# A change to a kernel

A Trainium2 kernel in Tile. Each change is traced through the code before it is run; then its result is given, and at the end why.

## The inputs

From the reference program:

~~~python
D_MODEL = 1024
BATCH = 1
SEQ = 512
DEPTH = 2
N_META = 16
CONV_GROUPS = 8
CONV_GROUP_DIM = 64
D_CONV = CONV_GROUPS * CONV_GROUP_DIM
CONV_WIDTH = 3
MLA_HEADS = 8
QK_NOPE = 64
QK_ROPE = 32
V_HEAD = 64
Q_LORA = 256
KV_LORA = 128
D_MLA = MLA_HEADS * V_HEAD
ROPE_BASE = 10000.0
Q_BLOCK = 128
NEG_INF = -1e30
D_FF = 2816
N_BRANCH = 2
ALPHA = (2 * DEPTH) ** 0.25
BETA = (8 * DEPTH) ** -0.25
LN_EPS = 1e-5
RMS_EPS = 1e-6
IN_SPLITS = (D_CONV, D_CONV, D_CONV, Q_LORA, KV_LORA, QK_ROPE, D_MODEL, D_MODEL)
D_IN = sum(IN_SPLITS)
kernel_name = 'hybrid_shortconv_mla_macaron_deepnorm'
_drawn_inputs = setup_inputs
def setup_inputs(seed: int = 0) -> dict:
    key = jax.random.key(seed)
    ks = jax.random.split(key, 18)
    L = DEPTH
    def dense(k, shape, scale=1.0):
        return jax.random.normal(k, shape, jnp.float32) * (scale * shape[-2] ** -0.5)
    def near_one(k, shape):
        return 1.0 + 0.02 * jax.random.normal(k, shape, jnp.float32)
    def small(k, shape):
        return 0.02 * jax.random.normal(k, shape, jnp.float32)
    return {
        'x': jax.random.normal(ks[0], (BATCH, SEQ, D_MODEL), jnp.float32),
        'meta_tokens': jax.random.normal(ks[1], (N_META, D_MODEL), jnp.float32),
        'ffn1_w_up': dense(ks[2], (L, D_MODEL, 2 * D_FF)),
        'ffn1_w_down': dense(ks[3], (L, D_FF, D_MODEL), BETA),
        'mix_w_in': dense(ks[4], (L, D_MODEL, D_IN)),
        'mix_b_gate': small(ks[5], (L, N_BRANCH, D_MODEL)),
        'conv_w': dense(ks[6], (L, CONV_WIDTH, D_CONV)),
        'q_norm_g': near_one(ks[7], (L, Q_LORA)),
        'w_uq': dense(ks[8], (L, Q_LORA, MLA_HEADS * (QK_NOPE + QK_ROPE))),
        'kv_norm_g': near_one(ks[9], (L, KV_LORA)),
        'w_ukv': dense(ks[10], (L, KV_LORA, MLA_HEADS * (QK_NOPE + V_HEAD))),
        'w_br_conv': dense(ks[11], (L, D_CONV, D_MODEL)),
        'w_br_mla': dense(ks[12], (L, D_MLA, D_MODEL)),
        'w_o': dense(ks[13], (L, D_MODEL, D_MODEL), BETA),
        'ffn2_w_up': dense(ks[14], (L, D_MODEL, 2 * D_FF)),
        'ffn2_w_down': dense(ks[15], (L, D_FF, D_MODEL), BETA),
        'ln_g': near_one(ks[16], (L, 3, D_MODEL)),
        'ln_b': small(ks[17], (L, 3, D_MODEL)),
    }
def setup_inputs(seed=0):
    import zlib
    import numpy as np
    out = dict(_drawn_inputs(seed))
    spreads = {}
    factors = {'meta_tokens': 2.675, 'mix_b_gate': 8.0, 'q_norm_g': 8.0, 'kv_norm_g': 8.0}
    for name, (base, spread) in spreads.items():
        noise = np.random.default_rng([zlib.crc32(name.encode()), seed]).standard_normal(out[name].shape)
        drawn = base * np.exp(spread * noise) if base else spread * noise
        out[name] = __import__('jax').numpy.asarray(drawn.astype(out[name].dtype))
    for name, factor in factors.items():
        out[name] = (out[name] * factor).astype(out[name].dtype)
    return out
~~~

## The kernel

This version passes the check below. Parts that the changes do not touch are left out, as marked.

~~~python
# ... lines 1 to 4 stand in the diff
from concourse import mybir
from concourse.masks import make_identity
from concourse._compat import with_exitstack
F32 = mybir.dt.float32
F32R = mybir.dt.float32r
BF16 = mybir.dt.bfloat16
I32 = mybir.dt.int32
AF = mybir.ActivationFunctionType
ALU = mybir.AluOpType
AX = mybir.AxisListType
P = 128
D = 1024
KD = D // P
KH = KD // 2
SEQ = 512
META = 16
T = SEQ + META
DEPTH = 2
D_FF = 2816
# ... lines 24 to 27 left out
ALPHA2 = 2.0 * (2 * DEPTH) ** 0.25
LN_EPS4 = 4.0 * 1e-5
RMS_EPS = 1e-6
# ... lines 31 to 41 stand in the diff
def trunk(ctx: ExitStack, tc: tile.TileContext, x, meta, f1_up, f1_dn, w_in, b_gate, conv_w, qn_g, w_uq,
          kvn_g, w_ukv, w_bc, w_bm, w_o, f2_up, f2_dn, ln_g, ln_b, rope, out):
    nc = tc.nc
    V, S, G, PE = nc.vector, nc.scalar, nc.gpsimd, nc.tensor
    const = ctx.enter_context(tc.tile_pool(name="const", bufs=1))
# ... lines 47 to 57 stand in the diff
        S.copy(hi, src)
        V.tensor_tensor(lo, src, hi.bitcast(F32), op=ALU.subtract)
    def mm3(ps, lhs, rhs, first, last, more=False):
        PE.matmul(ps, lhsT=lhs[0], rhs=rhs[0], start=first, stop=False, skip_group_check=more)
        PE.matmul(ps, lhsT=lhs[0], rhs=rhs[1], start=False, stop=False, skip_group_check=more)
        PE.matmul(ps, lhsT=lhs[1], rhs=rhs[0], start=False, stop=last, skip_group_check=more)
    def raw_tile(pool=rawp):
        return pool.tile([P, 1024], F32, name="raw")
# ... lines 66 to 68 left out
    def load(src, kc, cols, pool=rawp):
        raw = raw_tile(pool)[:, :kc * cols].rearrange("p (k c) -> p k c", c=cols)
        nc.sync.dma_start(raw, src.rearrange("(k p) c -> p k c", p=P))
        return raw
    def operand(raw, pool=wp):
# ... lines 74 to 81 stand in the diff
    make_identity(nc, idb)
    ones = const.tile([P, P], F32, name="ones")
    G.memset(ones, 1.0 / D)
    strip = const.tile([P, 256], BF16, name="strip")
    G.memset(strip, 0.0)
    G.affine_select(out=strip, in_=strip, pattern=[[1, 256]], compare_op=ALU.is_ge, fill=NEG, base=-P,
                    channel_multiplier=-1)
    strip2 = const.tile([P, 256], BF16, name="strip2")
    G.memset(strip2, 0.0)
    G.affine_select(out=strip2, in_=strip2, pattern=[[-1, 256]], compare_op=ALU.is_ge, fill=NEG, base=0,
                    channel_multiplier=1)
    lastm = const.tile([P, 16], BF16, name="lastm")
    G.memset(lastm, 0.0)
    G.affine_select(out=lastm, in_=lastm, pattern=[[1, 16]], compare_op=ALU.is_ge, fill=NEG, base=112,
                    channel_multiplier=-1)
    G.affine_select(out=lastm, in_=lastm, pattern=[[0, 16]], compare_op=ALU.is_ge, fill=NEG, base=-112,
# ... lines 98 to 150 stand in the diff
                PE.matmul(ps[0:n, at + 2 * i:at + 2 * i + 2], lhsT=a[:, i * n:(i + 1) * n], rhs=ones[:, 0:2],
                          start=j == 0, stop=j == len(parts) - 1)
        return ps[0:n, at:at + 2 * nt].rearrange("p (i c) -> p i c", c=2)[:, :, 0]
    def spread(c, n, nt, act, ps):
        ps = ps[:, :n * nt]
        for i in range(nt):
            dg = tmp(n)[0:n]
            if act:
                S.activation(dg, idf[0:n, 0:n], AF.Copy, scale=c[:, i:i + 1])
            else:
                V.tensor_scalar(dg, idf[0:n, 0:n], c[:, i:i + 1], None, op0=ALU.mult)
            PE.matmul(ps[:, i * n:(i + 1) * n], lhsT=ones[0:n, :], rhs=dg, start=True, stop=True)
        return ps
    def rsqrt(v, n, nt, by=float(D)):
        y, t, u = small(n, nt), small(n, nt), small(n, nt)
        V.tensor_scalar(y.bitcast(I32), v.bitcast(I32), 1, None, op0=ALU.logical_shift_right)
        V.tensor_scalar(y.bitcast(I32), y.bitcast(I32), -1.0, float(0x5f3759df), op0=ALU.mult, op1=ALU.add)
        V.tensor_tensor(t, y, y, op=ALU.mult)
        V.scalar_tensor_tensor(t, t, -0.5, v, op0=ALU.mult, op1=ALU.mult)
        V.scalar_tensor_tensor(y, t, 1.5, y, op0=ALU.add, op1=ALU.mult)
        V.tensor_tensor(t, y, y, op=ALU.mult)
        V.scalar_tensor_tensor(t, t, 0.375, v, op0=ALU.mult, op1=ALU.mult)
        V.scalar_tensor_tensor(u, t, -1.25, t, op0=ALU.add, op1=ALU.mult)
        V.tensor_scalar(u, u, by / 0.375, 1.875 * by, op0=ALU.mult, op1=ALU.add)
        V.tensor_tensor(y, u, y, op=ALU.mult)
        return y
# ... lines 177 to 186 stand in the diff
            rm = r[:, m, q0:q0 + w]
            sq = tmp(w)
# ... lines 189 to 228 stand in the diff
        return rm
    def project(ps, u, nk, rhs, q0, w):
        for k in range(nk):
            mm3(ps, (u[0][:, k, :], u[1][:, k, :]), (rhs[0][:, k, q0:q0 + w], rhs[1][:, k, q0:q0 + w]),
                k == 0, k == nk - 1)
    def combos(hv, th, tl):
# ... lines 235 to 267 stand in the diff
        g1, u2, u1, g2 = [load(w_up[k * 512:(k + 1) * 512, c:c + 256], KH, 256, pool)
                          for k, c, pool in ((0, f * P, rawp), (1, D_FF + f * P, fp), (0, D_FF + f * P, rawp),
                                             (1, f * P, rawp))]
        x1a, x2a, x2b = [[t[:, k0:k0 + KH, q:q + w] for t in (xh, xl)] for k0, q in ((0, qa), (KH, qa), (KH, qb))]
        t1, t2, t3, nt4 = [[t[:, i, :, :w] for t in (th, tl)] for i in range(4)]
        def product(ps, u, xs, first):
            for j in range(2):
# ... lines 275 to 283 stand in the diff
        s1 = raw_tile(fp).rearrange("p (k c) -> p k c", c=256)
        V.tensor_tensor(s1, u1, u2, op=ALU.add)
        V.tensor_tensor(u1, g1, u1, op=ALU.subtract)
        V.tensor_tensor(g1, s1, g1, op=ALU.subtract)
# ... lines 288 to 295 stand in the diff
            S.activation(sg[j], pa[j], AF.Silu)
        product(pb, operand(u1), t3, False)
        for j in range(2):
            V.tensor_tensor(u3s[j], pb[j], m1[j], op=ALU.add)
# ... lines 300 to 311 stand in the diff
            S.activation(u2s[j], u2s[j], AF.Silu)
            V.tensor_tensor(u2s[j], u2s[j], u3s[j], op=ALU.mult)
            split(hh[:, qb:qb + w], hl[:, qb:qb + w], u2s[j])
        return hs
# ... lines 316 to 367 stand in the diff
            n = len(hs)
# ... lines 369 to 404 stand in the diff
                if ci == 0 and mp == 0 and part == 0:
                    for i in range(4):
                        t0 = META + i * P
                        for half in range(2):
                            ps = psum2()
                            for kk in range(4):
                                k = half * 4 + kk
                                xf = tmp(P)
                                V.tensor_tensor(xf, xh[:, k, t0:t0 + P].bitcast(F32),
# ... lines 414 to 439 stand in the diff
                V.bn_aggr(mv, state[i])
                v, nb = small(P, 1), small(P, 1)
                V.tensor_scalar(v, mv[:, 1:2], LN_EPS4, None, op0=ALU.add)
                y = rsqrt(v, P, 1, 1.0)
                V.tensor_scalar(nb, mv[:, 0:1], y, -1.0, op0=ALU.mult, op1=ALU.mult)
                for c in range(2):
                    cs = slice(c * 512, (c + 1) * 512)
                    rc = rt[:, i, cs]
                    S.activation(rc, rc, AF.Identity, scale=y, bias=nb)
# ... lines 449 to 466 stand in the diff
            for q0, w in hv:
                ps = ps_of()[:, :w]
# ... lines 469 to 475 stand in the diff
        for d0, d1, s0 in ((0, 64, 0), (64, 80, 112), (80, 96, 96), (96, 128, 96)):
            split(ukr[0][:, :, d0:d1], ukr[1][:, :, d0:d1], raw[:, :, s0:s0 + d1 - d0])
# ... lines 478 to 501 stand in the diff
            for i in (1, 2):
                V.scalar_tensor_tensor(cs[:, s0:T], u[:, s0 + i:T + i], cw[i], cs[:, s0:T], op0=ALU.mult,
                                       op1=ALU.add)
# ... lines 505 to 510 left out
        kt = [[ap.tile([P, T], F32R, name=f"kt{i}{j}") for j in range(2)] for i in range(2)]
        zt = [ap.tile([P, 5, P], BF16, name="zt0")] * 2
        for i in range(2):
# ... lines 514 to 575 stand in the diff
    def heads_in(l, hv, wi, ap, ckn, cqn, kt, zt, ym, conv):
        qt = [[ap.tile([P, T], F32R, name=f"qt{i}{j}") for j in range(2)] for i in range(2)]
        for i in range(2):
# ... lines 579 to 711 left out
        for pr in range(4):
# ... lines 713 to 718 left out
                maxima(b)
            pys = [scores(b, vals, pr) for b in range(2)]
            normal(pr, pys)
# ... lines 722 to 728 stand in the diff
            tb = {}
            def hold(m, q0, w):
                tb[m, q0] = tmp(w)
                return tb[m, q0]
            gate(l, hv, wi, 1, m2, hold, psum)
            for i, (wbr, y) in enumerate(((w_bc, yc), (w_bm, ym))):
                ub = operand(load(wbr[l][:, m2 * P:(m2 + 2) * P], 4, 256))
                for j in range(2):
                    m = m2 + j
                    for q0, w in hv:
                        ps = psum()[:, :w]
                        project(ps, [t[:, :, j * P:(j + 1) * P] for t in ub], 4, y, q0, w)
                        th = r[:, m, q0:q0 + w] if i == 0 else tb[m, q0]
                        V.scalar_tensor_tensor(th, th, 1.0, ps, op0=ALU.add, op1=ALU.mult)
# ... lines 743 to 752 stand in the diff
                    rm = add_x(m, q0, w, G)
                V.scalar_tensor_tensor(rm, rm, ALPHA2, s, op0=ALU.mult, op1=ALU.subtract)
        def proj_o(m, u, q0, w):
            ps = psum()[:, :w]
            project(ps, u, KD, mg, q0, w)
# ... lines 758 to 790 stand in the diff
    f = np.float32
    inv = (f(1.0) / (f(10000.0) ** (np.arange(0, ROPE, 2, dtype=f) / f(ROPE)))).astype(f)
    ang = (np.arange(T, dtype=f)[:, None] * inv[None, :]).astype(f)
# ... lines 794 to 800 left out
    arrays, args = {}, []
# ... lines 802 to 810 left out
~~~

## The check

Each version is built for the chip and then run in the instruction-level simulator with its race detector on. The run must end, and the outputs must be finite and agree with the reference within bounds. A version can fail by a data race, a semaphore race, a deadlock, NaN or inf, wrong values, a read of memory that it has not written, or a refusal by the build. The simulator fills memory that was never written with NaN and refuses most reads of bytes that still belong to an earlier tile. Tile gives a tile its slot at its first write; tiles of one tag take their slots in the order in which the code first writes them, while other ready work may be reordered; a deadlock over slots is found when the kernel is built.

## Change 1, to the kernel above

~~~diff
--- before.py
+++ after.py
@@ -1,4 +1,4 @@
-from contextlib import ExitStack
+from contextlib import ExitStack, contextmanager
 import numpy as np
 import concourse.bass as bass
 import concourse.tile as tile
@@ -31,11 +31,10 @@
 NEG = -1e30
 SCALE = QKD ** -0.5
 FULL = ((0, 256), (256, 272))
-FULL2 = ((0, 272), (272, 256))
 TRIM = ((16, 256), (272, 256))
-EVEN = {FULL: ((0, 264), (264, 264)), FULL2: ((0, 264), (264, 264)), TRIM: TRIM}
-CHUNKS = ((0, 1), (1, 3), (3, 5), (5, 7), (7, 9), (9, 11))
-PLAIN = 2
+EVEN = {FULL: ((0, 264), (264, 264)), TRIM: TRIM}
+CHUNKS = ((0, 2), (2, 4), (4, 6), (6, 7), (7, 9), (9, 11))
+FFN_PS, MIX_PS = 4, 6
 KTILES = (0, 128, 256, 384, 400)
 C_B, C_C, C_H, C_CQ, C_KV, C_KR, C_GA, C_GB = 0, 512, 1024, 1536, 1792, 1920, 1952, 2976
 @with_exitstack
@@ -47,11 +46,19 @@
     tp = ctx.enter_context(tc.tile_pool(name="tmp", bufs=9))
     rawp = ctx.enter_context(tc.tile_pool(name="raw", bufs=4))
     wp = ctx.enter_context(tc.tile_pool(name="wp", bufs=4))
-    psp = ctx.enter_context(tc.tile_pool(name="psp", bufs=6, space=bass.MemoryType.PSUM))
+    banks = []
+    @contextmanager
+    def psum_split(n):
+        with tc.tile_pool(name="psp", bufs=1, space=bass.MemoryType.PSUM, reuse_waits="tile") as pool:
+            banks.append((pool, n))
+            yield
+            banks.pop()
     def psum():
-        return psp.tile([P, 512], F32, name="ps")
+        pool, n = banks[-1]
+        return pool.tile([P, 512], F32, name="ps", bufs=n)
     def psum2():
-        return psp.tile([P, 512], F32, name="pf", bufs=2)
+        pool, n = banks[-1]
+        return pool.tile([P, 512], F32, name="pf", bufs=8 - n)
     def tmp(w=272):
         return tp.tile([P, 272], F32, name="t")[:, :w]
     def split(hi, lo, src):
@@ -74,8 +81,8 @@
         u = unit(pool, raw.shape[1], raw.shape[2])
         split(*u, raw)
         return u
-    def columns(src, c):
-        return operand(load(src[:, c:c + P], KD, P))
+    def columns(src, c, pool=wp):
+        return operand(load(src[:, c:c + P], KD, P), pool)
     idf = const.tile([P, P], F32, name="idf")
     make_identity(nc, idf)
     idb = const.tile([P, P], BF16, name="idb")
@@ -98,53 +105,60 @@
                     channel_multiplier=1)
     cosT = const.tile([P, T], F32, name="cosT")
     sinT = const.tile([P, T], F32, name="sinT")
-    prm = const.tile([P, 208], F32, name="prm")
-    LG, LB, BG, QG, KG, CW, NG = 0, 48, 96, 128, 132, 134, 160
+    prm = const.tile([P, 160], F32, name="prm")
+    LG, LB, BG, QG, KG, CW = 0, 48, 96, 128, 132, 134
     def col(i):
         return prm[:, i:i + 1]
     xh = const.tile([P, KD, T], F32R, name="xh")
     xl = const.tile([P, KD, T], F32R, name="xl")
     r = const.tile([P, KD, T], F32, name="r")
-    with tc.tile_pool(name="xload", bufs=1, reuse_waits="tile") as xp:
+    def tokens_in(xt, c0):
+        for k in range(KD):
+            ps = psum()[:, :256]
+            for i in range(2):
+                PE.transpose(ps[:, i * P:(i + 1) * P], xt[i][:, k * P:(k + 1) * P], idf)
+            split(xh[:, k, c0:c0 + 256], xl[:, k, c0:c0 + 256], ps)
+            yield
+    def load_tokens(pool, i0):
+        xt = [raw_tile(pool) for _ in range(2)]
+        for i in range(2):
+            nc.sync.dma_start(xt[i], x[0, (i0 + i) * P:(i0 + i + 1) * P, :])
+        return xt
+    with tc.tile_pool(name="xload", bufs=1, reuse_waits="tile") as xp, psum_split(4):
         mt = xp.tile([META, D], F32, name="mt")
+        xt = load_tokens(rawp, 0)
         nc.sync.dma_start(mt, meta)
-        xt = [xp.tile([P, D], F32, name=f"xt{i}") for i in range(4)]
-        for i in range(4):
-            nc.sync.dma_start(xt[i], x[0, i * P:(i + 1) * P, :])
-        pa = xp.tile([P, P], F32, name="pa")
-        pb = xp.tile([32, P], F32, name="pb")
-        G.memset(pb, 0.0)
-        nc.scalar.dma_start(pa[0:48, :], ln_g.rearrange("l s (m p) -> (l s m) p", p=P))
-        nc.scalar.dma_start(pa[48:96, :], ln_b.rearrange("l s (m p) -> (l s m) p", p=P))
-        nc.scalar.dma_start(pa[96:128, :], b_gate.rearrange("l s (m p) -> (l s m) p", p=P))
-        nc.scalar.dma_start(pb[0:4, :], qn_g.rearrange("l (m p) -> (l m) p", p=P))
-        nc.scalar.dma_start(pb[4:6, :], kvn_g)
-        nc.scalar.dma_start(pb[6:30, :], conv_w.rearrange("l s (m p) -> (l s m) p", p=P))
-        nc.scalar.dma_start(cosT, rope[0])
-        nc.scalar.dma_start(sinT, rope[1])
+        for _ in tokens_in(xt, META):
+            pass
         pm = psum()
         for k in range(KD):
             PE.transpose(pm[:, k * META:(k + 1) * META], mt[:, k * P:(k + 1) * P], idf[0:META, 0:META])
-        pv = pm[:, 0:KD * META].rearrange("p (k c) -> p k c", c=META)
-        split(xh[:, :, 0:META], xl[:, :, 0:META], pv)
-        S.copy(r[:, :, 0:META], pv)
-        for h in range(2):
-            for k in range(KD):
-                ps = psum()[:, :256]
-                for i in range(2):
-                    PE.transpose(ps[:, i * P:(i + 1) * P], xt[2 * h + i][:, k * P:(k + 1) * P], idf)
-                c0 = META + h * 256
-                split(xh[:, k, c0:c0 + 256], xl[:, k, c0:c0 + 256], ps)
-                S.copy(r[:, k, c0:c0 + 256], ps)
+        split(xh[:, :, 0:META], xl[:, :, 0:META], pm[:, 0:KD * META].rearrange("p (k c) -> p k c", c=META))
+    def rest_in(pool):
+        xt = load_tokens(pool, 2)
+        pa, pb = tmp(P), tmp(P)[0:32]
+        G.memset(pb, 0.0)
+        for dst, src in ((pa[0:48], ln_g.rearrange("l s (m p) -> (l s m) p", p=P)),
+                         (pa[48:96], ln_b.rearrange("l s (m p) -> (l s m) p", p=P)),
+                         (pa[96:128], b_gate.rearrange("l s (m p) -> (l s m) p", p=P)),
+                         (pb[0:4], qn_g.rearrange("l (m p) -> (l m) p", p=P)), (pb[4:6], kvn_g),
+                         (pb[6:30], conv_w.rearrange("l s (m p) -> (l s m) p", p=P)),
+                         (cosT, rope[0]), (sinT, rope[1])):
+            nc.gpsimd.dma_start(dst, src)
+        yield
+        yield from tokens_in(xt, META + 256)
         ps = psum()
         PE.transpose(ps[:, 0:P], pa, idf)
         PE.transpose(ps[:, P:P + 32], pb, idf[0:32, 0:32])
         V.tensor_copy(prm[:, 0:160], ps[:, 0:160])
         V.tensor_scalar(prm[:, BG:BG + 32], prm[:, BG:BG + 32], 0.5, None, op0=ALU.mult)
-        V.tensor_scalar(prm[:, NG:NG + 48], prm[:, LG:LG + 48], -1.0, None, op0=ALU.mult)
-    TOKENS = {256: (128, 2), 264: (88, 3), 272: (68, 4)}
+        for m in range(KD):
+            V.tensor_tensor(r[:, m, :], xh[:, m, :].bitcast(F32), xl[:, m, :].bitcast(F32), op=ALU.add)
+            if m % 4 == 3:
+                yield
+    TOKENS = {256: (128, 2), 272: (68, 4)}
     def small(n, nt):
-        return tp.tile([P, 4], F32, name="sm", bufs=8)[0:n, 0:nt]
+        return tp.tile([P, 8], F32, name="sm", bufs=8)[0:n, 0:nt]
     def token_sums(ps, at, parts, n, nt):
         for i in range(nt):
             for j, a in enumerate(parts):
@@ -177,10 +191,12 @@
     class Norm:
         def __init__(self, idx, pool):
             self.idx, self.pool, self.sums, self.y = idx, pool, {}, {}
-        def shift_by(self, q0, w):
+        def sums_tile(self, i, w):
+            return self.pool.tile([P, 272], F32, name=("rs", "rq")[i], bufs=1)[:, :w]
+        def shift_by(self, q0, w, i):
             ps = psum()[:, :w]
             PE.matmul(ps, lhsT=ones, rhs=r[:, 0, q0:q0 + w], start=True, stop=True)
-            s = tmp(w)
+            s = self.sums_tile(i, w)
             V.tensor_scalar(s, ps, float(KD), None, op0=ALU.mult)
             return s
         def add(self, m, q0, w):
@@ -189,40 +205,47 @@
             S.activation(sq, rm, AF.Square)
             if m == 0:
                 self.sums[q0] = (rm, sq)
-            elif m < KD - 1:
+            else:
                 s, q = self.sums[q0]
-                s2, q2 = s, q
                 if m == 1:
-                    s2, q2 = [self.pool.tile([P, 272], F32, name=n, bufs=1)[:, :w] for n in ("rs", "rq")]
-                    self.sums[q0] = (s2, q2)
+                    self.sums[q0] = [self.sums_tile(i, w) for i in range(2)]
+                s2, q2 = self.sums[q0]
                 V.tensor_tensor(s2, s, rm, op=ALU.add)
                 G.tensor_tensor(q2, q, sq, op=ALU.add)
-            else:
-                s, q = self.sums[q0]
-                n, nt = TOKENS[w]
-                ps = psum()
-                mean = token_sums(ps, 0, (s, rm), n, nt)
-                ex2 = token_sums(ps, 2 * nt, (q, sq), n, nt)
-                mu, v, my = small(n, nt), small(n, nt), small(n, nt)
-                V.tensor_copy(mu, mean)
-                V.tensor_tensor(v, mu, mu, op=ALU.mult)
-                V.scalar_tensor_tensor(v, ex2, LN_EPS4, v, op0=ALU.add, op1=ALU.subtract)
-                y = rsqrt(v, n, nt)
-                V.tensor_tensor(my, mu, y, op=ALU.mult)
-                self.y[q0] = y, my
-        def spread(self, q0, w):
+        def run(self, q0, w):
+            idx = self.idx
             n, nt = TOKENS[w]
-            y, my = self.y[q0]
-            self.y[q0] = spread(y, n, nt, False, psum2()), spread(my, n, nt, True, psum2())
-        def finish(self, m, q0, w):
-            idx = self.idx
-            y, my = self.y[q0]
-            rm = r[:, m, q0:q0 + w]
-            bt = tmp(w)
-            S.activation(bt, my, AF.Identity, scale=col(NG + idx * KD + m), bias=col(LB + idx * KD + m))
-            V.scalar_tensor_tensor(rm, rm, col(LG + idx * KD + m), y, op0=ALU.mult, op1=ALU.mult)
-            V.tensor_tensor(rm, rm, bt, op=ALU.add)
-            split(xh[:, m, q0:q0 + w], xl[:, m, q0:q0 + w], rm)
+            s, q = self.sums[q0]
+            ps = psum2()
+            mean = token_sums(ps, 0, (s,), n, nt)
+            ex2 = token_sums(ps, 2 * nt, (q,), n, nt)
+            mu, mud, v = small(n, nt), small(n, nt), small(n, nt)
+            V.tensor_copy(mu, mean)
+            V.tensor_scalar(mud, mean, float(D), None, op0=ALU.mult)
+            V.tensor_tensor(v, mu, mu, op=ALU.mult)
+            V.scalar_tensor_tensor(v, ex2, LN_EPS4, v, op0=ALU.add, op1=ALU.subtract)
+            y = rsqrt(v, n, nt)
+            yield
+            mean = tmp(w)
+            S.copy(mean, spread(mud, n, nt, True, psum2()))
+            for m in range(KD):
+                rm = r[:, m, q0:q0 + w]
+                G.tensor_tensor(rm, rm, mean, op=ALU.subtract)
+            yield
+            y = spread(y, n, nt, False, psum2())
+            yield
+            for m in range(KD):
+                rm = r[:, m, q0:q0 + w]
+                hi, lo = [t[:, m, q0:q0 + w] for t in (xh, xl)]
+                g, b = [col(i + idx * KD + m) for i in (LG, LB)]
+                V.scalar_tensor_tensor(rm, rm, g, y, op0=ALU.mult, op1=ALU.mult)
+                if idx % 3:
+                    S.activation(rm, rm, AF.Identity, bias=b)
+                    split(hi, lo, rm)
+                else:
+                    S.activation(hi, rm, AF.Identity, bias=b)
+                    V.scalar_tensor_tensor(lo, rm, b, hi.bitcast(F32), op0=ALU.add, op1=ALU.subtract)
+                yield
     def add_x(m, q0, w, eng):
         rm = r[:, m, q0:q0 + w]
         eng.tensor_tensor(rm, xh[:, m, q0:q0 + w].bitcast(F32), xl[:, m, q0:q0 + w].bitcast(F32), op=ALU.add)
@@ -235,33 +258,52 @@
         (qa, w), (qb, _) = hv
         for k in range(KH):
             a1, b1, a2, b2 = [r[:, m, q:q + w] for m in (k, KH + k) for q in (qa, qb)]
-            G.tensor_tensor(a1, b1, a1, op=ALU.subtract)
-            G.tensor_tensor(b1, b2, b1, op=ALU.subtract)
-            G.tensor_tensor(b2, b2, a1, op=ALU.subtract)
-            G.tensor_tensor(a2, a2, b2, op=ALU.subtract)
-            for i, t in enumerate((a1, b2, b1, a2)):
+            t1, t2, t3, nt4 = [tmp(w) for _ in range(4)]
+            for i, (t, x1, x2) in enumerate(((t1, b1, a1), (t2, b2, t1), (t3, b2, b1), (nt4, a2, t2))):
+                G.tensor_tensor(t, x1, x2, op=ALU.subtract)
                 split(th[:, i, k, :w], tl[:, i, k, :w], t)
-    def up_plain(hp, fp, w_up, f, hv, mid, pending):
-        o = []
-        for c in (f * P, D_FF + f * P):
-            o.append([operand(load(w_up[k * 512:(k + 1) * 512, c:c + 256], KH, 256)) for k in range(2)])
-        hs = [[hp.tile([P, T], F32R, name=n) for n in ("hh", "hl")] for _ in range(2)]
+    def up_start(hp, dp, w_up, hv, pending, th, tl):
+        def half(i, p, pool):
+            c = i * D_FF + 2 * p * P
+            return [operand(load(w_up[k * 512:(k + 1) * 512, c:c + 256], KH, 256), pool) for k in range(2)]
+        def product(o, j, q0, w):
+            ps = psum()[:, :w]
+            for k in range(KD):
+                mm3(ps, [t[:, k % KH, j * P:(j + 1) * P] for t in o[k // KH]], [t[:, k, q0:q0 + w] for t in (xh, xl)],
+                    k == 0, k == KD - 1)
+            return ps
+        hs = [[hp.tile([P, T], F32R, name=n) for n in ("hh", "hl")] for _ in range(4)]
+        def silu(o, j, m, q0, w):
+            ps = product(o, j, q0, w)
+            sg[m, q0] = tmp(w)
+            S.activation(sg[m, q0], ps, AF.Silu)
+        def times(o, j, m, q0, w):
+            ps = product(o, j, q0, w)
+            hh, hl = [t[:, q0:q0 + w] for t in hs[m]]
+            t = sg.pop((m, q0))
+            V.tensor_tensor(t, t, ps, op=ALU.mult)
+            split(hh, hl, t)
+        sg = {}
+        def step(part):
+            if part == 0:
+                next(pending, None)
+        g0, u0, g1 = half(0, 0, wp), half(1, 0, wp), half(0, 1, dp)
+        for part, (q0, w) in enumerate(hv):
+            for j in range(2):
+                silu(g0, j, j, q0, w)
+                step(part)
+                times(u0, j, j, q0, w)
+                step(part)
+            if part == 0:
+                for _ in pending:
+                    pass
+            for j in range(2):
+                silu(g1, j, 2 + j, q0, w)
+        combos(EVEN[hv], th, tl)
+        u1 = half(1, 1, wp)
         for q0, w in hv:
-            for j, (hh, hl) in enumerate(hs):
-                p = [psum()[:, :w] for _ in range(2)]
-                for i in range(2):
-                    for k in range(KD):
-                        mm3(p[i], [t[:, k % KH, j * P:(j + 1) * P] for t in o[i][k // KH]],
-                            [t[:, k, q0:q0 + w] for t in (xh, xl)], k == 0, k == KD - 1)
-                sg = tmp(w)
-                S.activation(sg, p[0], AF.Silu)
-                V.tensor_tensor(sg, sg, p[1], op=ALU.mult)
-                split(hh[:, q0:q0 + w], hl[:, q0:q0 + w], sg)
-            if pending:
-                pending()
-                pending = None
-        for step in mid:
-            step()
+            for j in range(2):
+                times(u1, j, 2 + j, q0, w)
         return hs
     def up_seven(hp, fp, w_up, f, hv, mid, th, tl):
         (qa, w), (qb, _) = hv
@@ -275,9 +317,11 @@
                 for k in range(KH):
                     mm3(ps[j], [t[:, k, j * P:(j + 1) * P] for t in u], [t[:, k, :] for t in xs],
                         first and k == 0, k == KH - 1, not first)
-        pa, pb, pc = [[psum()[:, :w] for _ in range(2)] for _ in range(3)]
+        def pair():
+            return [psum()[:, :w] for _ in range(2)]
         hs = [[hp.tile([P, T], F32R, name=n) for n in ("hh", "hl")] for _ in range(2)]
         m1, u2s, u3s, sg = [[tmp(w) for _ in range(2)] for _ in range(4)]
+        pa, pb = pair(), pair()
         product(pa, operand(g1), x1a, True)
         for j in range(2):
             S.copy(m1[j], pa[j])
@@ -288,8 +332,9 @@
         product(pb, operand(g1), t2, True)
         for j in range(2):
             V.tensor_tensor(u2s[j], pb[j], m1[j], op=ALU.add)
-        product(pc, operand(s1), t1, True)
         mid[0]()
+        if mid[2]:
+            mid[1]()
         product(pa, operand(g2), x2a, False)
         V.tensor_tensor(g2, g2, g1, op=ALU.subtract)
         for j in range(2):
@@ -300,12 +345,22 @@
         product(pb, operand(u2), nt4, False)
         for j in range(2):
             hh, hl = hs[j]
-            V.tensor_tensor(u3s[j], pc[j], u3s[j], op=ALU.add)
             V.tensor_tensor(m1[j], pb[j], m1[j], op=ALU.add)
             V.tensor_tensor(sg[j], sg[j], m1[j], op=ALU.mult)
             split(hh[:, qa:qa + w], hl[:, qa:qa + w], sg[j])
-        mid[1]()
+        if mid[2]:
+            mid[2](hs)
+        pc = pair()
+        product(pc, operand(s1), t1, True)
+        if mid[2]:
+            mid[3]()
+        for j in range(2):
+            V.tensor_tensor(u3s[j], pc[j], u3s[j], op=ALU.add)
+        if not mid[2]:
+            mid[1]()
         product(pc, operand(g2), x2b, False)
+        if mid[2]:
+            mid[3]()
         for j in range(2):
             hh, hl = hs[j]
             V.tensor_tensor(u2s[j], pc[j], u2s[j], op=ALU.add)
@@ -316,52 +371,54 @@
     def ffn(l, w_up, w_dn, idx, hv, pending, tail=None):
         with tc.tile_pool(name="ffn_t", bufs=1, reuse_waits="tile") as ttp, \
                 tc.tile_pool(name="ffn_h", bufs=8, reuse_waits="tile") as hp, \
-                tc.tile_pool(name="ffn_w", bufs=2, reuse_waits="tile") as dp:
+                tc.tile_pool(name="ffn_w", bufs=2, reuse_waits="tile") as dp, psum_split(FFN_PS):
             th, tl = [ttp.tile([P, 4, KH, 264], F32R, name=n) for n in ("th", "tl")]
             norm = Norm(idx, dp)
-            down = tail(dp, ttp) if tail else down_features(hv, norm)
-            def unit_down(ci, hs, mp, pool, parts):
-                f0, n = 2 * CHUNKS[ci][0], len(hs)
-                u = operand(load(w_dn[f0 * P:(f0 + n) * P, mp * 256:(mp + 1) * 256], n, 256), pool)
-                return lambda part: down(ci, hs, mp, u, part)
-            prev = None
-            for ci, (p0, p1) in enumerate(CHUNKS):
-                hs = []
-                todo = []
-                if prev:
-                    todo = [(ci - 1, prev, mp) for mp in range(4)]
-                n = p1 - p0
+            down = tail(dp) if tail else down_features(hv, norm)
+            def weights(ci, mp, pool):
+                f0, f1 = [2 * c for c in CHUNKS[ci]]
+                return load(w_dn[f0 * P:f1 * P, mp * 256:(mp + 1) * 256], f1 - f0, 256, pool)
+            def by_tile(u, n):
+                return [[t[:, k, :] for t in u] for k in range(n)]
+            def steps(ci, hs, mps):
+                def step(_=None):
+                    for mp in mps:
+                        u = by_tile(operand(weights(ci, mp, rawp), dp), len(hs))
+                        for part in range(2):
+                            down(ci, hs, mp, u, part)
+                return step
+            def last_units():
+                for mp in range(4):
+                    raw = weights(last, mp, dp)
+                    if mp < 2:
+                        ds.append(by_tile(operand(raw, dp), 4))
+                    else:
+                        ds.append([])
+                        for k in range(0, 4, 2):
+                            u = [hp.tile([P, T], F32R, name=n)[:, :512].rearrange("p (k c) -> p k c", c=256)
+                                 for n in ("hh", "hl")]
+                            split(*u, raw[:, k:k + 2, :])
+                            ds[mp] += by_tile(u, 2)
+            def down_last(hs, part):
+                for mp in range(4):
+                    down(last, hs, mp, ds[mp], part)
+            def early(now):
+                last_units()
+                down_last(ready + now, 0)
+            ds, last = [], len(CHUNKS) - 1
+            hs = up_start(hp, dp, w_up, hv, pending if l or idx else pending(dp), th, tl)
+            prev = hs
+            for ci, (p0, p1) in enumerate(CHUNKS[1:], 1):
+                ready = []
                 for p in range(p0, p1):
-                    now, todo = todo[:4 // n], todo[4 // n:]
-                    def run(a):
-                        def step():
-                            for args in a:
-                                d = unit_down(*args, dp, None)
-                                for part in range(2):
-                                    d(part)
-                        return step
-                    mid = [run(now[:1]), run(now[1:])]
-                    if p < PLAIN:
-                        hs += up_plain(hp, dp, w_up, 2 * p, hv, mid, pending if p == 0 else None)
-                        if p == 0:
-                            combos(EVEN[hv], th, tl)
-                    else:
-                        hs += up_seven(hp, dp, w_up, 2 * p, EVEN[hv], mid, th, tl)
-                prev = hs
-            tail_units = down.last(ttp)
-            ds = []
-            n = len(prev)
-            f0 = 2 * CHUNKS[-1][0]
-            for mp in range(4):
-                u = [t[:, mp, :n] for t in tail_units]
-                split(*u, load(w_dn[f0 * P:, mp * 256:(mp + 1) * 256], n, 256, dp))
-                ds.append(u)
-            for part in range(2 if not tail else 4):
-                for mp, u in enumerate(ds):
-                    down(len(CHUNKS) - 1, prev, mp, u, part)
-                    if part == 1 and mp == 0 and not tail:
-                        norm.spread(*hv[0])
-            return down.end
+                    mps = ((0, 1), (2, 3)) if p1 - p0 == 1 else ((0,), (1,)) if p == p0 else ((2,), (3,))
+                    mid = [steps(ci - 1, prev, mp) for mp in mps] + ([early, down.step] if p == 10 else [None])
+                    ready += up_seven(hp, dp, w_up, 2 * p, EVEN[hv], mid, th, tl)
+                prev = ready
+            if tail:
+                down.close()
+            down_last(prev, 1)
+            return down.end()
     def down_features(hv, norm):
         def down(ci, hs, mp, u, part):
             q0, w = hv[part]
@@ -369,36 +426,39 @@
             for j in range(2):
                 m = 2 * mp + j
                 final = ci == len(CHUNKS) - 1
-                if final and part == 1 and mp:
-                    for i in range(8 * (2 * mp - 2 + j) // 6, 8 * (2 * mp - 1 + j) // 6):
-                        norm.finish(i, *hv[0])
                 ps = psum()[:, :w] if final else psum2()[:, :w]
                 for k in range(n):
-                    mm3(ps, [t[:, k, j * P:(j + 1) * P] for t in u], [t[:, q0:q0 + w] for t in hs[k]],
+                    mm3(ps, [t[:, j * P:(j + 1) * P] for t in u[k]], [t[:, q0:q0 + w] for t in hs[k]],
                         k == 0, k == n - 1)
                 if ci == 0:
-                    rm = add_x(m, q0, w, V)
+                    rm = r[:, m, q0:q0 + w]
                     V.scalar_tensor_tensor(rm, rm, ALPHA2, ps, op0=ALU.mult, op1=ALU.add)
                     if m == 0:
-                        shifts[part] = norm.shift_by(q0, w)
+                        shifts[part] = norm.shift_by(q0, w, part)
                     G.tensor_tensor(rm, rm, shifts[part], op=ALU.subtract)
                 else:
                     rm = r[:, m, q0:q0 + w]
                     V.tensor_tensor(rm, rm, ps, op=ALU.add)
                 if final:
                     norm.add(m, q0, w)
-        def last(ttp):
-            return [ttp.tile([P, 4, 4, 256], F32R, name=n) for n in ("th", "tl")]
+                    if part:
+                        if m:
+                            step()
+                        if m > 5:
+                            step()
+        def step():
+            if "run" not in state:
+                state["run"] = norm.run(*hv[0])
+            next(state["run"], None)
         def end():
-            norm.spread(*hv[1])
-            for m in range(KD):
-                norm.finish(m, *hv[1])
+            return norm.run(*hv[1])
+        state = {}
         shifts = {}
-        down.last, down.end = last, end
+        down.step, down.end = step, end
         return down
     def down_tokens(l):
         rt = r.rearrange("p k t -> p (k t)")[:, 0:4 * D].rearrange("p (i d) -> p i d", d=D)
-        def make(dp, ttp):
+        def make(dp):
             state = {}
             def down(ci, hs, mp, u, part):
                 last = ci == len(CHUNKS) - 1
@@ -414,26 +474,27 @@
                                                 xl[:, k, t0:t0 + P].bitcast(F32), op=ALU.add)
                                 PE.transpose(ps[:, kk * P:(kk + 1) * P], xf, idf)
                             S.activation(rt[:, i, half * 512:(half + 1) * 512], ps, AF.Copy, scale=ALPHA2)
-                for i in ((part,) if last else (2 * part, 2 * part + 1)):
+                for i in (2 * part, 2 * part + 1):
                     ps = psum()[:, :256] if last else psum2()[:, :256]
                     t0 = META + i * P
                     n = len(hs)
                     for k in range(n):
-                        mm3(ps, [t[:, t0:t0 + P] for t in hs[k]], [t[:, k, :] for t in u], k == 0, k == n - 1)
+                        mm3(ps, [t[:, t0:t0 + P] for t in hs[k]], u[k], k == 0, k == n - 1)
                     rm = rt[:, i, mp * 256:(mp + 1) * 256]
                     V.tensor_tensor(rm, rm, ps, op=ALU.add)
                     if last and mp % 2:
                         c = mp // 2
                         if c == 0:
-                            state[i] = dp.tile([P, 2, 6], F32, name="st", bufs=2)
+                            state[i] = dp.tile([P, 2, 6], F32, name="st", bufs=4)
                         V.bn_stats(state[i][:, c, :], rt[:, i, c * 512:(c + 1) * 512])
-                        if c == 1:
+                        if c == 1 and part:
                             end(i)
-            def last(ttp):
-                gb = state["gb"] = [dp.tile([P, D], F32, name=n) for n in ("wh", "wl")]
+            def close():
+                gb = state["gb"] = [wp.tile([P, D], F32R, name=n).bitcast(F32) for n in ("wh", "wl")]
                 for t, p in zip(gb, (ln_g, ln_b)):
                     nc.gpsimd.dma_start(t, p[l, 2:3, :].partition_broadcast(P))
-                return [ttp.tile([P, 4, 4, 256], F32R, name=n) for n in ("th", "tl")]
+                for i in range(2):
+                    end(i)
             def end(i):
                 gb = state["gb"]
                 mv = dp.tile([P, 2], F32, name="mv", bufs=2)
@@ -449,18 +510,18 @@
                     V.tensor_tensor(rc, rc, gb[0][:, cs], op=ALU.mult)
                     V.tensor_tensor(rc, rc, gb[1][:, cs], op=ALU.add)
                     nc.sync.dma_start(out[0, i * P:(i + 1) * P, cs], rc)
-            down.last, down.end = last, lambda: None
+            down.close, down.step, down.end = close, lambda: None, lambda: None
             return down
         return make
     def mixer(l, hv, pending):
         wi = w_in[l]
-        with tc.tile_pool(name="mix_y", bufs=1, reuse_waits="tile") as yp:
+        with tc.tile_pool(name="mix_y", bufs=1, reuse_waits="tile") as yp, psum_split(MIX_PS):
             yc = [yp.tile([P, 4, T], F32R, name=f"yc{i}") for i in range(2)]
             ym = [yp.tile([P, 4, T], F32R, name=f"ym{i}") for i in range(2)]
             with tc.tile_pool(name="att", bufs=1, reuse_waits="tile") as ap:
                 attention(l, hv, wi, ap, yc, ym, pending)
             with tc.tile_pool(name="mrg", bufs=1, reuse_waits="tile") as mp_:
-                return merge(l, hv, wi, mp_, yc, ym)
+                return merge(l, hv, wi, yp, mp_, yc, ym)
     def gate(l, hv, wi, i, m2, dst, ps_of):
         for j in range(2):
             u = columns(wi, (C_GA, C_GB)[i] + (m2 + j) * P)
@@ -469,7 +530,6 @@
                 project(ps, u, KD, (xh, xl), q0, w)
                 S.activation(dst(m2 + j, q0, w), ps, AF.Tanh, bias=col(BG + (l * 2 + i) * KD + m2 + j), scale=0.5)
     def attention(l, hv, wi, ap, yc, ym, pending):
-        kv = FULL2 if hv is TRIM else hv
         ukv = columns(wi, C_KV)
         raw = load(wi[:, C_KR - 96:C_KR + 32], KD, P)
         ukr = unit()
@@ -478,24 +538,28 @@
         ckn = [ap.tile([P, T], F32R, name=f"ckn{i}") for i in range(2)]
         cqn = [ap.tile([P, 2, T], F32R, name=f"cqn{i}") for i in range(2)]
         cs_of = {}
-        def conv_c(j):
-            cs = cs_of[j] = ap.tile([P, T], F32, name="cs", bufs=1)
-            uc = columns(wi, C_C + j * P)
-            for q0, w in FULL:
-                ps = psum2()[:, :w]
-                project(ps, uc, KD, (xh, xl), q0, w)
-                S.copy(cs[:, q0:q0 + w], ps)
-        def conv_h(j):
+        def conv_c(j, uc, part):
+            if part == 0:
+                cs_of[j] = [ap.tile([P, T + 2], F32, name=n, bufs=1) for n in ("cs", "u")]
+            q0, w = FULL[part]
+            ps = psum2()[:, :w]
+            project(ps, uc, KD, (xh, xl), q0, w)
+            S.copy(cs_of[j][0][:, q0:q0 + w], ps)
+        def conv_h(j, uh, part):
+            cs, u = cs_of[j]
+            q0, w = FULL[part]
+            if part == 0:
+                G.memset(u[:, 0:2], 0.0)
+            ps = psum2()[:, :w]
+            project(ps, uh, KD, (xh, xl), q0, w)
+            V.tensor_tensor(u[:, 2 + q0:2 + q0 + w], cs[:, q0:q0 + w], ps, op=ALU.mult)
+        def conv(j):
             if j:
-                conv_c(j)
-            cs = cs_of[j]
-            u = ap.tile([P, T + 2], F32, name="u", bufs=1)
-            G.memset(u[:, 0:2], 0.0)
-            uh = columns(wi, C_H + j * P)
-            for q0, w in FULL:
-                ps = psum2()[:, :w]
-                project(ps, uh, KD, (xh, xl), q0, w)
-                V.tensor_tensor(u[:, 2 + q0:2 + q0 + w], cs[:, q0:q0 + w], ps, op=ALU.mult)
+                for step, c in ((conv_c, C_C), (conv_h, C_H)):
+                    uu = columns(wi, c + j * P)
+                    for part in range(2):
+                        step(j, uu, part)
+            cs, u = cs_of[j]
             s0 = hv[0][0]
             cw = [col(CW + (l * 3 + i) * 4 + j) for i in range(3)]
             S.activation(cs[:, s0:T], u[:, s0:T], AF.Copy, scale=cw[0])
@@ -514,62 +578,72 @@
             G.memset(zt[i], 0.0)
             G.memset(kt[i][0][96:97, :].bitcast(F32), -1.0)
             G.memset(kt[i][1][96:97, :].bitcast(F32), 0.0)
-        with tc.tile_pool(name="low", bufs=1, reuse_waits="tile") as lp:
+        with tc.tile_pool(name="low", bufs=1, reuse_waits="tile") as lp, \
+                tc.tile_pool(name="low_w", bufs=2, reuse_waits="tile") as lwp:
             ckv, krot = [lp.tile([P, T], F32, name=n) for n in ("ckv", "krot")]
             cq = [lp.tile([P, T], F32, name=f"cq{i}") for i in range(2)]
             ucq = [columns(wi, C_CQ + j * P) for j in range(2)]
             def first(part):
-                q0, w = kv[part]
+                q0, w = FULL[part]
                 n, nt = TOKENS[w]
                 ps = psum()[:, :w]
                 project(ps, ukv, KD, (xh, xl), q0, w)
                 S.copy(ckv[:, q0:q0 + w], ps)
                 sk = tmp(w)
                 S.activation(sk, ps, AF.Square)
+                step(part)
                 ps = psum()[:, :w]
                 project(ps, ukr, KD, (xh, xl), q0, w)
+                step(part)
                 a, b = tmp(w), tmp(w)
                 V.tensor_tensor(a[64:96], ps[96:128], cosT[96:128, q0:q0 + w], op=ALU.mult)
                 V.tensor_tensor(b[64:96], ps[64:96], sinT[64:96, q0:q0 + w], op=ALU.mult)
                 V.tensor_tensor(krot[64:96, q0:q0 + w], a[64:96], b[64:96], op=ALU.add)
-                p0, w0 = hv[part]
                 sq = []
                 for j in range(2):
-                    ps = psum()[:, :w0]
-                    project(ps, ucq[j], KD, (xh, xl), p0, w0)
-                    S.copy(cq[j][:, p0:p0 + w0], ps)
-                    t = tmp(w0)
+                    ps = psum()[:, :w]
+                    project(ps, ucq[j], KD, (xh, xl), q0, w)
+                    S.copy(cq[j][:, q0:q0 + w], ps)
+                    t = tmp(w)
                     S.activation(t, ps, AF.Square)
                     sq.append(t)
+                for _ in range(KD + 1):
+                    step(part)
                 return sk, sq
+            def step(part):
+                if part == 0:
+                    next(pending, None)
             def second(part, sk, sq):
-                res = []
-                for parts, mul, (q0, w) in (((sk,), 8.0, kv[part]), (sq, 4.0, hv[part])):
-                    n, nt = TOKENS[w]
-                    ms = token_sums(psum(), 0, parts, n, nt)
-                    v = small(n, nt)
-                    V.tensor_scalar(v, ms, mul, RMS_EPS, op0=ALU.mult, op1=ALU.add)
-                    res.append((rsqrt(v, n, nt), n, nt))
-                return res
+                n, nt = TOKENS[FULL[part][1]]
+                v = small(n, 2 * nt)
+                for i, (parts, mul) in enumerate((((sk,), 8.0), (sq, 4.0))):
+                    V.tensor_scalar(v[:, i * nt:(i + 1) * nt], token_sums(psum(), 0, parts, n, nt), mul, RMS_EPS,
+                                    op0=ALU.mult, op1=ALU.add)
+                return rsqrt(v, n, 2 * nt)
             def third(part, res):
-                for i, (q0, w) in enumerate((kv[part], hv[part])):
-                    y = spread(*res[i], False, psum())
-                    for c, gi, hi, lo in (((ckv, KG + l, ckn[0], ckn[1]),) if i == 0 else
-                                          [(cq[j], QG + 2 * l + j, cqn[0][:, j], cqn[1][:, j]) for j in range(2)]):
+                q0, w = FULL[part]
+                n, nt = TOKENS[w]
+                for i, of in enumerate((((ckv, KG + l, ckn[0], ckn[1]),),
+                                        [(cq[j], QG + 2 * l + j, cqn[0][:, j], cqn[1][:, j]) for j in range(2)])):
+                    y = spread(res[:, i * nt:(i + 1) * nt], n, nt, False, psum())
+                    for c, gi, hi, lo in of:
                         c = c[:, q0:q0 + w]
                         V.scalar_tensor_tensor(c, c, col(gi), y, op0=ALU.mult, op1=ALU.mult)
                         split(hi[:, q0:q0 + w], lo[:, q0:q0 + w], c)
             sums = first(0)
-            pending()
+            uc, uh = [columns(wi, c, lwp) for c in (C_C, C_H)]
+            conv_c(0, uc, 0)
+            conv_h(0, uh, 0)
             res = second(0, *sums)
             sums = first(1)
             third(0, res)
             res = second(1, *sums)
-            conv_c(0)
+            conv_c(0, uc, 1)
+            conv_h(0, uh, 1)
             third(1, res)
             for i in range(2):
                 split(kt[i][0][64:96, :], kt[i][1][64:96, :], krot[64:96, :])
-        heads(l, hv, wi, ckn, cqn, kt, zt, ym, conv_h)
+        heads(l, hv, wi, ckn, cqn, kt, zt, ym, conv)
     def heads(l, hv, wi, *args):
         with tc.tile_pool(name="hds", bufs=1, reuse_waits="tile") as ap:
             heads_in(l, hv, wi, ap, *args)
@@ -722,7 +796,7 @@
             gate_a(2 * pr)
             if pr < 3:
                 conv(pr + 1)
-    def merge(l, hv, wi, mp_, yc, ym):
+    def merge(l, hv, wi, yp, mp_, yc, ym):
         mg = [mp_.tile([P, KD, T], F32R, name=f"mg{i}") for i in range(2)]
         norm = Norm(l * 3 + 1, mp_)
         for m2 in range(0, KD, 2):
@@ -743,10 +817,9 @@
                         if i == 1:
                             V.tensor_tensor(th, th, r[:, m, q0:q0 + w], op=ALU.add)
                             split(mg[0][:, m, q0:q0 + w], mg[1][:, m, q0:q0 + w], th)
-        hv = FULL2 if hv is FULL else hv
-        for q0, w in hv:
+        for i, (q0, w) in enumerate(hv):
             rm = add_x(0, q0, w, G)
-            s = norm.shift_by(q0, w)
+            s = norm.shift_by(q0, w, i)
             V.tensor_scalar(s, s, ALPHA2, None, op0=ALU.mult)
             for m in range(KD):
                 if m:
@@ -758,33 +831,31 @@
             rm = r[:, m, q0:q0 + w]
             V.tensor_tensor(rm, rm, ps, op=ALU.add)
             norm.add(m, q0, w)
-        held = []
+        units = []
         for m in range(KD):
-            u = columns(w_o[l], m * P)
+            raw = load(w_o[l][:, m * P:(m + 1) * P], KD, P)
+            if m < 4:
+                u = operand(raw)
+            else:
+                t = yp.tile([P, 4, T], F32R, name=("yc0", "yc1", "ym0", "ym1")[m - 4]).rearrange("p a b -> p (a b)")
+                u = [t[:, i * D:(i + 1) * D].rearrange("p (k c) -> p k c", c=P) for i in range(2)]
+                split(*u, raw)
+            units.append(u)
             proj_o(m, u, *hv[0])
-            if m < 5:
-                proj_o(m, u, *hv[1])
-            else:
-                held.append((m, u))
-        todo = list(range(KD))
-        for m, u in held:
-            proj_o(m, u, *hv[1])
-            if m == 5:
-                norm.spread(*hv[0])
-            for _ in range(3 if m > 5 else 2):
-                norm.finish(todo.pop(0), *hv[0])
-        def end():
-            norm.spread(*hv[1])
-            for m in range(KD):
-                norm.finish(m, *hv[1])
-        return end
-    pending = None
+        run = None
+        for m in range(KD):
+            proj_o(m, units[m], *hv[1])
+            run = run or norm.run(*hv[0])
+            for _ in range((1, 1, 0, 2, 2, 2, 2, 1)[m]):
+                next(run, None)
+        return norm.run(*hv[1])
+    pending = rest_in
     for l in range(DEPTH):
         last = l == DEPTH - 1
         hv = TRIM if last else FULL
-        pending = ffn(l, f1_up[l], f1_dn[l], l * 3, FULL2 if l else FULL, pending)
+        pending = ffn(l, f1_up[l], f1_dn[l], l * 3, FULL, pending)
         pending = mixer(l, hv, pending)
-        pending = ffn(l, f2_up[l], f2_dn[l], l * 3 + 2, TRIM if last else FULL2, pending, down_tokens(l) if last else None)
+        pending = ffn(l, f2_up[l], f2_dn[l], l * 3 + 2, hv, pending, down_tokens(l) if last else None)
 _INS = ['x', 'meta_tokens', 'ffn1_w_up', 'ffn1_w_down', 'mix_w_in', 'mix_b_gate', 'conv_w', 'q_norm_g', 'w_uq',
         'kv_norm_g', 'w_ukv', 'w_br_conv', 'w_br_mla', 'w_o', 'ffn2_w_up', 'ffn2_w_down', 'ln_g', 'ln_b']
 def _rope_rows():
~~~

### Trace

1. The diff in order.
- Import and constants: FULL2 and PLAIN go, CHUNKS keeps six chunks with new bounds, FFN_PS=4, MIX_PS=6.
- PSUM: one fixed pool becomes `psum_split(n)`, n "ps" plus 8-n "pf" slots per phase.
- Setup: `prm` shrinks to 160; token rows 256 to 511, parameters and `r` move into generator `rest_in`.
- `Norm`: `rs`/`rq` also hold shifts; statistics move from `add` into generator `run`.
- FFN: `combos` uses tmp tiles, `up_plain` becomes `up_start`, `up_seven` delays `pc`, and the last chunk's weights go into dp and hp slots.
- Tail: `st` bufs=4, `close` puts gains in `wp`.
- Mixer: FULL for latents, early conv through `low_w`, batched `rsqrt`, `w_o` units 4 to 7 in the yc/ym slots.

2. Startup. Does part 0 of `up_start` read unwritten columns? It reads 0 to 255; META supplies 0 to 15 and `tokens_in(xt, META)` 16 to 271. `for _ in pending: pass` stands before part 1, so 272 to 527, `prm` and `r` are traced before their readers. `pb` is memset before its three DMAs. `next(pending)` needs a generator: `pending(dp)` applies only at l=0, idx=0. Closed.

3. Does `r` hold the right x? `combos` no longer overwrites it. In `run`, idx%3==0 leaves the bias out of `rm`, but that norm feeds the mixer, where `add_x` rebuilds r from xh+xl. For idx%3 of 1 or 2, `S.activation(rm, rm, AF.Identity, bias=b)` completes it before the next `combos` and `ci == 0` update. Closed.

4. Arithmetic. `ones` is 1/D, so `mud = mean*D` spreads back to mean, and y carries `by=D` likewise. Then (r-mean)*g*y+b is formed, with lo equal to that minus hi. The RMS factors 8 and 4 turn 1/1024 into 1/128 and 1/256. `small` has 8 columns for 2*nt=8. TOKENS has 256 and 272, the only widths in FULL and TRIM.

5. Generator counts. `run` has three yields and then eight, so 11 calls do all work. Attention gives 1+1+9=11. The last FFN chunk gives two `mid[3]`, seven for m=1 to 7, two for m=6 and 7: 11. Merge gives 1+1+0+2+2+2+2+1=11. None falls short.

6. hp slots, 8 per name. Chunk 0 holds four, chunk 1 adds four. At p=10 the previous four are consumed by `mid[0]` and `mid[1]`, p=9 and p=10 hold four, and `last_units` takes four for mp 2 and 3. That is exactly 8. dp wh/wl: mp 0 and 1 take both. dp raw: s1 stays live through `early`, but u2 is finished at `operand(u2)`, so one slot serves the four loads in turn, as slots come from a free pool.

7. PSUM "ps", 4 slots. At p=2, pa and pb hold all four when `mid[0]` reaches `shift_by`, a fifth tile. Is it a cycle? The next pa products need g2, wp and x, not `shifts`; `silu(pa)` then frees banks. `down` uses "pf" meanwhile, and its V update empties each pf before the G subtraction waits for the shift. The shift result uses `rs`/`rq` rather than the ninth tmp. Other ready work may be issued, so this stalls but has no cycle. pc follows the shifts and is not needed to release pa.

8. tmp, 9 slots. In `up_start` sg holds four (two per part for g1) and `combos` takes four per k: 8, with the next k reusing released ones. In `up_seven` eight are held at mids; at p=10 m1 and sg are done before `early`, leaving room for squares, mean and dg.

9. `rs`/`rq`, bufs=1. Part 0 sums are read by the first `run` segment in the first `mid[3]`, before part 1 adds write them. In merge that segment follows `proj_o(0, hv[1])`, where m==0 writes only sq. Closed.

10. The suspicious place: `return down.end()` and `return norm.run(*hv[1])` return generators not yet started, so `s, q = self.sums[q0]` and `token_sums` are issued after ffn_w or mrg has closed. Are those bytes already another tile's? Each tile's release depends on all its accessors, the late matmuls included, and a later tile over those bytes waits tile by tile (`reuse_waits="tile"`). A cycle is possible only if the late read needs a tile that waits for it. In the mixer the read follows `project(ps, ukv...)`; `ckv`, `kt` and `zt` may wait, but the matmul needs only rs, rq, ones and a "pf" bank. In `up_start` it follows the product with g0 from `wp`; only g1 in dp may wait. No cycle. That a read after the close is accepted rests on that release rule; the risk stays.

11. FFN bytes per partition: visible const 57888, tmp and sm 10048, raw 16384, wp 32768 (4 KiB units), th/tl 33792, hp 33792, dp 26960 (wh/wl 16384, raw 8192, rs/rq 2176, st and mv 208). The total is 211632 against the Trainium skill's about 208 KiB usable on its SBUF page. Padding and unseen const tiles are not formed, but the growth from the old code is st +96 and sm +128 against prm -192, a net 32 bytes. The mixer while `low` and `low_w` are open: 117088 + 33792 + att 26640 + low 8448 + low_w 16384 = 202352, inside.

12. Operands. New G operations have SBUF inputs only: r, `mean` copied out by S, tmp. This keeps the Trainium skill's rule, on its PSUM page, that GpSimd cannot touch PSUM. The new V operations have one PSUM tensor input each. The w_o views need 2048 of yc0's 2112 elements, and the yc/ym readers in merge precede them. In the tail, `close` runs after the `up_seven` operands, state[0] and state[1] are filled by `down_last(..., 0)`, and four `st` slots hold all four.

13. Weighing: counts of slots, yields and columns agree. The riskiest access is the late read of rs/rq in step 10, closed by a release that depends on every accessor; next is the fifth "ps" tile in step 7. A pass is the forecast, with real doubt over step 10, which would show as a read of a tile no longer owned.

Verdict before the run: it passes the check (chance of passing: 60 in 100).

### Result

The version passed the check.

## Why change 1 passed

A near version deadlocked:

~~~text
DeadlockException: Deadlock detected!
Tile ps_918 (needed by I-919, InstMatmult from kernel.py::196) is waiting for a slot of tag 'ps' (without tag= or offset=, a tile's tag is its name) of pool 'psp' (bufs=4); all of that tag's slots are held by ps_830, ps_831, ps_832, ps_833.
Tile raw_1594 (needed by I-1595, InstDMACopy from kernel.py::78) is waiting for a slot of tag 'raw' (without tag= or offset=, a tile's tag is its name) of pool 'ffn_w' (bufs=2); all of that tag's slots are held by raw_1207, raw_1259.
[cut]
~~~

From that version to this one:

~~~diff
--- before.py
+++ after.py
@@ -192,8 +192,10 @@
         def __init__(self, idx, pool):
             self.idx, self.pool, self.sums, self.y = idx, pool, {}, {}
-        def shift_by(self, q0, w):
+        def sums_tile(self, i, w):
+            return self.pool.tile([P, 272], F32, name=("rs", "rq")[i], bufs=1)[:, :w]
+        def shift_by(self, q0, w, i):
             ps = psum()[:, :w]
             PE.matmul(ps, lhsT=ones, rhs=r[:, 0, q0:q0 + w], start=True, stop=True)
-            s = tmp(w)
+            s = self.sums_tile(i, w)
             V.tensor_scalar(s, ps, float(KD), None, op0=ALU.mult)
             return s
@@ -207,5 +209,5 @@
                 s, q = self.sums[q0]
                 if m == 1:
-                    self.sums[q0] = [self.pool.tile([P, 272], F32, name=n, bufs=1)[:, :w] for n in ("rs", "rq")]
+                    self.sums[q0] = [self.sums_tile(i, w) for i in range(2)]
                 s2, q2 = self.sums[q0]
                 V.tensor_tensor(s2, s, rm, op=ALU.add)
@@ -433,5 +435,5 @@
                     V.scalar_tensor_tensor(rm, rm, ALPHA2, ps, op0=ALU.mult, op1=ALU.add)
                     if m == 0:
-                        shifts[part] = norm.shift_by(q0, w)
+                        shifts[part] = norm.shift_by(q0, w, part)
                     G.tensor_tensor(rm, rm, shifts[part], op=ALU.subtract)
                 else:
@@ -816,7 +818,7 @@
                             V.tensor_tensor(th, th, r[:, m, q0:q0 + w], op=ALU.add)
                             split(mg[0][:, m, q0:q0 + w], mg[1][:, m, q0:q0 + w], th)
-        for q0, w in hv:
+        for i, (q0, w) in enumerate(hv):
             rm = add_x(0, q0, w, G)
-            s = norm.shift_by(q0, w)
+            s = norm.shift_by(q0, w, i)
             V.tensor_scalar(s, s, ALPHA2, None, op0=ALU.mult)
             for m in range(KD):
~~~

The place that could most easily have broken is the first shift in `up_seven` at p=2. When `mid[0]()` runs, `pa` and `pb` hold all four "ps" slots (`FFN_PS` is 4), and `shift_by` asks for a fifth. A slot comes back only after `S.activation(sg[j], pa[j], AF.Silu)`, whose output `sg` is a tmp tile first written later.

The passing line `s = self.sums_tile(i, w)` puts the shift in "rs" or "rq", so `sg` waits for no shift: silu frees `pa`, and the shift matmul gets its slot.

In the near version the line is `s = tmp(w)`. The check states that tiles of one tag are first written in code order, so `sg` must follow `s` in tag "t". But `s` needs the shift's "ps", which waits for `pa`, which waits for `sg`: a cycle. The message's ps_918 is needed by an InstMatmult at kernel.py::196, which the diff's header places on the `PE.matmul` in `shift_by`. The holders ps_830 to ps_833 are likely `pa` and `pb`; the tmp side is not in the lines printed, so that half rests on the code and the stated rule. The raw_1594 wait is likely downstream.

Both shifts also stay live until chunk 0's last unit, beside up to eight tmp tiles: ten against nine slots. That is a second pressure, not run alone.

On a chip. No chip run of this version is shown, and a pass in the simulator leaves that open.

The trace in hindsight. The forecast was right. Step 7 decided it: it named the fifth "ps" tile, and that silu frees `pa` without the shift. It did not state the in-tag order that makes `s = tmp(w)` fatal, and ranked the late read first.

Step 7, "the ninth tmp", is false: there are two shifts, one per part, and with four tmp tiles held at that `mid[0]` they would be the fifth and sixth. Step 8, "eight are held at mids", is false: at `mid[0]` only `m1` and `u2s` are written, four, and at the later mids `u2s` and `u3s`, four (at p=10 `mid[1]` follows `mid[0]` directly, so there it is still `m1` and `u2s`). Step 12, "one PSUM tensor input each", should read at most one: the `V.tensor_tensor` that rebuilds `r` in `rest_in` has none.

The sums of step 11 and the counts of step 5 recount correctly. The pass settles the doubt of step 10 for the simulator: the late sums read is accepted.

To carry over. When a long-lived tile moves into or out of a shared tag, check whether its first write waits for a PSUM slot whose release needs a later tile of that same tag.
